# A change to a kernel

A Trainium2 kernel in raw Bass. Each change is traced through the code before it is run; then its result is given, and at the end why.

## The inputs

From the reference program:

~~~python
D_MODEL = 1024
BATCH = 1
SEQ = 256
DEPTH = 2
PLE_DIM = 256
D_FF = 2752
M_HEADS = 4
M_HEAD_DIM = 256
M_WIDTH = M_HEADS * M_HEAD_DIM
M_CHUNK = 64
CONV_K = 4
A_Q_HEADS = 16
A_KV_HEADS = 4
A_HEAD_DIM = 64
A_GROUP = A_Q_HEADS // A_KV_HEADS
A_WIDTH = A_Q_HEADS * A_HEAD_DIM
A_KV_WIDTH = A_KV_HEADS * A_HEAD_DIM
WINDOW = 128
A_BLOCK = 128
EPS = 1e-6
N_IN = 4 * M_WIDTH + 2 * M_HEADS + A_WIDTH + 2 * A_KV_WIDTH + 2 * D_MODEL
D_MIX = D_MODEL
A_DIM = D_MIX // 4
A_GROUPS = 4
A_CHUNK = 128
B_HEAD_DIM = 128
B_DIM = D_MIX // 2
B_HEADS = B_DIM // B_HEAD_DIM
B_CONV = 4
B_CHUNK = 64
C_HEAD_DIM = 64
C_DIM = D_MIX - A_DIM - B_DIM
C_HEADS = C_DIM // C_HEAD_DIM
C_CONFIGS = ((128, 1), (512, 4), (2048, 16))
C_QBLOCK = 128
ROPE_THETA = 10000.0
IN_SIZES = (A_DIM, A_DIM, 3 * B_DIM, B_DIM, B_HEADS, B_HEADS, C_DIM, C_DIM, C_DIM)
D_IN = sum(IN_SIZES)
D_FF_2 = ((8 * D_MODEL // 3 + 127) // 128) * 128
N_EXPERTS = 8
TOP_K = 2
N_DENSE = (DEPTH + 1) // 2
def setup_inputs(seed=0):
    out = dict(first_inputs(seed))
    for name, value in second_inputs(seed + 1).items():
        if name != "x":
            out[name + "_2"] = value
    return out
def setup_inputs(seed=0):
    import zlib
    import numpy as np
    out = dict(_drawn_inputs(seed))
    spreads = {}
    factors = {'ffn1_norm': 2.697,
     'm_conv_b': 8.0,
     'm_igate_b': 46.714,
     'm_out_norm': 3.387,
     'a_q_norm': 8.0,
     'a_k_norm': 6.312,
     'a_sinks': 31.293,
     'ple_norm': 4.234,
     'a_ln_g_2': 26.464,
     'a_ln_b_2': 25.271,
     'a_bs_2': 22.019,
     'b_norm_g_2': 7.558}
    for name, (base, spread) in spreads.items():
        noise = np.random.default_rng([zlib.crc32(name.encode()), seed]).standard_normal(out[name].shape)
        drawn = base * np.exp(spread * noise) if base else spread * noise
        out[name] = __import__('jax').numpy.asarray(drawn.astype(out[name].dtype))
    for name, factor in factors.items():
        out[name] = (out[name] * factor).astype(out[name].dtype)
    return out
~~~

## The kernel

This version passes the check below. Parts that the changes do not touch are left out, as marked.

~~~python
from contextlib import ExitStack, contextmanager
import numpy as np
import concourse.bass as bass
from concourse import mybir
F32 = mybir.dt.float32
F32R = mybir.dt.float32r
U32 = mybir.dt.uint32
ALU = mybir.AluOpType
ACT = mybir.ActivationFunctionType
AX = mybir.AxisListType
P = 128
T = 256
D = 1024
KT = D // P
LAYERS = 2
# ... lines 16 to 18 left out
ALPHA = float((2.0 * LAYERS) ** 0.25)
SLAB = 2048
RAW = 3
SPLIT = 3
WIDE = 256
CHUNKS = 11
# ... lines 25 to 29 left out
EXPERTS = 8
def ffn_stream(parts):
    chunks = [(g, u, d, at, c) for g, u, d, at in parts for c in range(CHUNKS)]
    out = []
    for i, (g, u, d, at, c) in enumerate(chunks):
        out += [((g, u), at, "gu", (c, 0)), ((g, u), at, "gu", (c, 1))]
        if i:
            _, _, d0, at0, c0 = chunks[i - 1]
            out.append((d0, at0, "rows", 2 * P * c0))
    _, _, d0, at0, c0 = chunks[-1]
    return out + [(d0, at0, "rows", 2 * P * c0)]
# ... lines 41 to 58 left out
def layer2_stream(l):
    s = cols("w_in_2", (l,), QKV1, 6)
    for first in (AV1, AU1, CQ1, CK1, CV1, Z1, Z1 + WIDE):
        s += cols("w_in_2", (l,), first, 1)
# ... lines 63 to 71 stand in the diff
        for name, w in (("m_conv_w", 64), ("m_conv_b", 16), ("m_out_norm", 8), ("a_q_norm", 1),
                        ("a_k_norm", 1), ("a_sinks", 16), ("m_igate_b", 1), ("m_fgate_b", 1),
# ... lines 74 to 97 left out
    one = np.zeros((P, N_CONST), np.float32)
# ... lines 99 to 134 left out
class Count:
    def __init__(self, eng, slabs):
        self.eng, self.slabs = eng, slabs
        self.n = {}
        self.block = 0
    def get(self, key):
        return self.n.get(key, 0)
    def add(self, key, k=1):
        self.n[key] = self.get(key) + k
        return self.n[key]
    def at(self, name, value):
        assert value > 0, name
        return value
    def next(self, name, k=1):
        return self.at(name, self.add(("seen", name), k))
    def one(self, name):
        self.add(("made", name))
        return 1
    def own(self, name):
        return self.at(name, self.get(("made", name)))
    def slab(self):
        return self.add("slab") - 1
    def due(self, m):
        out = []
        while self.get("conv") <= min(m, self.slabs - 1):
            out.append(self.add("conv") - 1)
        return out
    def align(self):
        for who in ("act_unit", "dve_unit"):
            if self.get(who) % 2:
                self.add(who)
SEMS = """slab_in0 slab_in1 slab_in2 hi_done lo_done slab_used setup_in setup_done p_in
row_in0 row_in1 var_ready dev_ready sw_in sw_hi sw_ready acc_full g_full t_full u_ready x_hi h_hi ss_ready rinv_ready pr_ready sp_ready ple_mul
act_step dve_step act_full dve_full act_free dve_free
sq_ready std_ready std_taken x2_ready resid sil_ready h_mul h_ready
gate_abs gate_ln rows_ready conv_done qk_ready sqa_ready an_ready
# ... lines 171 to 180 stand in the diff
        def sb(name, width, dt=F32):
            return ctx.enter_context(nc.sbuf_tensor(name, [P, width], dt))
        def ps(name, banks):
            return ctx.enter_context(nc.psum_tensor(name, [P, banks, 512], F32))
        S = {name: ctx.enter_context(nc.semaphore(name)) for name in SEMS}
# ... lines 186 to 189 left out
        U = sb("U", 2 * D)
        x2 = sb("x2", 2 * KT * T, F32R)
        x2m = sb("x2m", 2 * KT * T, F32R)
# ... lines 193 to 198 left out
        ones = sb("ones", T)
# ... lines 200 to 203 left out
        acc = ps("acc", 4)
        actb = ps("actb", 2)
        dveb = ps("dveb", 2)
# ... lines 207 to 209 left out
        ht3 = ht[:, :].rearrange("p (b d) -> p b d", b=2)
        u3 = U[:, :].rearrange("p (b d) -> p b d", b=2)
        gain3 = gain[:, :].rearrange("p (s d) -> p s d", s=2)
        x2v = x2[:, :].rearrange("p (s k t) -> p s k t", s=2, k=KT)
        x2mv = x2m[:, :].rearrange("p (s k t) -> p s k t", s=2, k=KT)
        h2v = x2m[:, 0:2048].rearrange("p (b s k t) -> p b s k t", b=2, s=2, k=2)
        psv = x2m[:, 2048:3072].rearrange("p (s k t) -> p s k t", s=2, k=2)
        ss, rinv_t, mv_t, st_t, dev = nrm[:, 0:2], nrm[:, 2:4], nrm[:, 4:8], nrm[:, 8:32], nrm[:, 32:34]
        def piece(t3, b, dh):
            return t3[:, b, dh * 512:(dh + 1) * 512]
        def asf(ap):
            return ap.bitcast(F32)
        def c1(name, rows=P, first=0, width=None):
            o, w = CONST[name]
            return con[0:rows, o + first:o + first + (width or w)]
# ... lines 225 to 228 left out
        def cut(width, at=None):
            o = off[0] if at is None else at
            if at is None:
                off[0] += width
            assert o + width <= MIXW, (o, width)
            return mix[:, o:o + width]
# ... lines 235 to 272 left out
        X = cut(8 * P, at=12672)
# ... lines 274 to 281 left out
        comb = cut(96, at=17840)
# ... lines 283 to 289 left out
        OT, silz = U[:, 0:1024], U[:, 1024:2048]
        sqo = MT
# ... lines 292 to 297 stand in the diff
        def t2(name, first=0, width=None):
            o, w = CONST2[name]
            return tab[:, o + first:o + first + (width or w)]
# ... lines 301 to 303 left out
        block = ctx.enter_context(nc.Block())
        @block.sync
        def _(sp):
            sp.dma_start(ht3, x_t).then_inc(S["setup_in"], 16)
            sp.dma_start(par[:, :], params).then_inc(S["setup_in"], 16)
            sp.dma_start(con[:, :], const).then_inc(S["setup_in"], 16)
            raw3 = raw[:, :].rearrange("p (r f) -> p r f", r=RAW)
            for r in range(RAW):
                sp.dma_start(raw3[:, r, :], stream[r]).then_inc(S[f"slab_in{r}"], 16)
# ... lines 313 to 324 stand in the diff
        @block.gpsimd
        def _(pool):
            nc.gpsimd.memset(ones[:, :], 1.0)
            nc.gpsimd.memset(eps[:, 0:1], EPS)
# ... lines 329 to 335 stand in the diff
            def mm3(out, lh, ll, rh, rl, start, stop):
                mm(out, lh, rh, start, False)
                mm(out, lh, rl, False, False)
                return mm(out, ll, rh, False, stop)
            def unit(who, freed_by):
                k = c.get(who + "_unit")
                c.add(who + "_unit")
                if (who, k % 2) in owner:
                    name, v = owner[who, k % 2]
                    pe.wait_ge(S[name], c.at(name, v))
                owner[who, k % 2] = (freed_by, c.add(("frees", freed_by)))
                return bank_of[who][:, k % 2, :]
            def slab():
                n = c.slab()
                pe.wait_ge(S["lo_done"], c.at("lo_done", n + 1))
                s = n % SPLIT
                return wh[:, s * SLAB:(s + 1) * SLAB], wl[:, s * SLAB:(s + 1) * SLAB]
# ... lines 353 to 375 left out
            def by_tokens(bank, x, k, b, w, first, width, start, stop):
                h, l = w
                xh, xl = x[:, 0, k, b * P:(b + 1) * P], x[:, 1, k, b * P:(b + 1) * P]
                mm(bank, xh, h[:, first:first + width], start, False)
                mm(bank, xh, l[:, first:first + width], False, False)
                return mm(bank, xl, h[:, first:first + width], False, stop)
# ... lines 382 to 403 left out
            def ffn(chunks):
                c.align()
                def gate_up(k):
                    w = [slab(), None]
                    for b in range(2):
                        bank = unit("act", "h_mul")
                        for i in range(KT):
                            if k == 0 and i % 4 == 0:
                                pe.wait_ge(S["x2_ready"], c.next("x2_ready"))
                            if b == 0 and i == 4:
                                w[1] = slab()
                            m = by_tokens(bank, x2v, i, b, w[i // 4], i % 4 * 512, 512, i == 0, i == KT - 1)
                            if b == 1 and i == 3:
                                m.then_inc(S["slab_used"], 1)
                        m.then_inc(S["slab_used" if b else "g_full"], 1)
                def turn(k):
                    bank = unit("dve", "h_ready")
                    for b in range(2):
                        pe.wait_ge(S["h_mul"], c.next("h_mul"))
                        o = (k % 2) * 512 + b * T
                        for f in range(2):
                            m = pe.transpose(bank[:, f * T + b * P:f * T + (b + 1) * P],
                                             HF[c.block][:, o + f * P:o + (f + 1) * P], c1("ident"))
                    m.then_inc(S["t_full"], 1)
                def down(k):
                    pe.wait_ge(S["h_ready"], c.next("h_ready"))
                    row_tiles(h2v[:, k % 2], 0, k == 0, k == chunks - 1)
                for k in range(chunks):
                    gate_up(k)
                    if k:
# ... lines 434 to 439 stand in the diff
                for k in range(KT):
                    o = k * GATES
                    m = mm3(bank[0:GATES, 0:T], swh[:, o:o + GATES], swl[:, o:o + GATES], x2v[:, 0, k, :], x2v[:, 1, k, :],
                            k == 0, k == KT - 1)
                m.then_inc(S["dve_full"], 1)
# ... lines 445 to 587 left out
            def layer2(l):
# ... lines 589 to 705 left out
                pe.wait_ge(S["yp_ready"], c.next("yp_ready", 3))
                c.add(("frees", "yp_ready"), 2)
                pe.wait_ge(S["ha_ready"], c.at("ha_ready", 8 * layers1 + 2 * (l + 1)))
                for j in range(4):
                    row_tiles(x2mv, 2 * j, j == 0, j == 3)
# ... lines 711 to 717 stand in the diff
            def route():
                pe.wait_ge(S["sw_ready"], c.next("sw_ready"))
                pe.wait_ge(S["x2_ready"], c.at("x2_ready", c.get(("seen", "x2_ready")) + 4))
                bank = unit("dve", "top_logits")
                for b in range(2):
# ... lines 723 to 728 stand in the diff
                layer1(l)
            turn_tokens(ht3)
            if layers2:
                pe.wait_ge(S["tab_in"], 16)
            for l in range(layers2):
                c.block = 1
# ... lines 735 to 741 stand in the diff
                    r, d = m % RAW, m % SPLIT
                    act.wait_ge(S[f"slab_in{r}"], c.at(f"slab_in{r}", 16 * (m // RAW + 1)))
                    if m >= SPLIT:
                        act.wait_ge(S["slab_used"], c.at("slab_used", m - SPLIT + 1))
                    go(wh[:, d * SLAB:(d + 1) * SLAB], raw[:, r * SLAB:(r + 1) * SLAB],
                       ACT.Copy).then_inc(S["hi_done"], c.one("hi_done"))
            def slab():
                n = c.slab()
                ahead(n + 2)
                return n
# ... lines 752 to 760 left out
            def x_hi(b):
# ... lines 762 to 771 left out
                   accum_out=ss[:, b:b + 1]).then_inc(S["ss_ready"], c.one("ss_ready"))
            def roots(b, n):
# ... lines 774 to 779 stand in the diff
                       bias=eps[:, 1:2]).then_inc(S["dev_ready"], c.one("dev_ready"))
            def bank_in(full=None):
                k = c.get("act_unit")
                c.add("act_unit")
                if full is None:
                    act.wait_ge(S["act_full"], c.next("act_full"))
                else:
                    act.wait_ge(S["slab_used"], c.at("slab_used", full + 1))
                return actb[:, k % 2, :]
# ... lines 789 to 796 left out
            def ffn(chunks, scaled, beside=None):
# ... lines 798 to 800 left out
                made = c.get(("seen", "h_mul"))
                for k in range(chunks):
# ... lines 803 to 817 left out
                    act.wait_ge(S["t_full"], c.next("t_full"))
                    go(h2v[:, k % 2, 0], dveb[:, k % 2, :].rearrange("p (f t) -> p f t", f=2),
                       ACT.Copy).then_inc(S["h_hi"], c.one("h_hi"))
                    if k:
                        ahead(n + 5)
                    if beside is not None:
# ... lines 824 to 829 stand in the diff
            def heads_in(dst, tokens=False):
                n = slab()
# ... lines 832 to 958 left out
            def layer2(l):
# ... lines 960 to 1018 left out
                for i in range(2 + 2):
                    if i < 2:
                        nk = i + 1
                        sc = scb2[:, i * 1024:i * 1024 + 4 * nk * P].rearrange("p (h k) -> p h k", h=4)
                        st = small2[:, (i % 2) * 32:(i % 2 + 1) * 32]
# ... lines 1024 to 1035 left out
                load_gain()
                load_gain()
# ... lines 1038 to 1044 stand in the diff
                    c.align()
                    deviations()
# ... lines 1047 to 1050 left out
            def conv_out(j):
                go(QKC[c.block][:, j * 512:(j + 1) * 512], CACC[c.block][:, (j % 2) * 512:(j % 2 + 1) * 512], ACT.Silu).then_inc(S["qk_ready"], c.one("qk_ready"))
# ... lines 1053 to 1061 left out
            if layers2:
                act.dma_start(tab, const2).then_inc(S["tab_in"], 16)
                act.dma_start(gmw, gmlp_w[0]).then_inc(S["gmlp_in"], 16)
                act.wait_ge(S["tab_in"], 16)
                act.wait_ge(S["gmlp_in"], 16)
            for l in range(layers2):
                c.block = 1
# ... lines 1069 to 1075 stand in the diff
                for m in c.due(to):
                    r, d = m % RAW * SLAB, m % SPLIT * SLAB
                    dve.wait_ge(S["hi_done"], c.at("hi_done", m + 1))
                    TT(wl[:, d:d + SLAB], raw[:, r:r + SLAB], asf(wh[:, d:d + SLAB]),
                       ALU.subtract).then_inc(S["lo_done"], c.one("lo_done"))
            def slab():
                n = c.slab()
                ahead(n + 2)
                return n
            def bank_in(full=None):
                k = c.get("dve_unit")
                c.add("dve_unit")
                if full is None:
                    dve.wait_ge(S["dve_full"], c.next("dve_full"))
                else:
                    dve.wait_ge(S["slab_used"], c.at("slab_used", full + 1))
                return dveb[:, k % 2, :]
# ... lines 1093 to 1097 left out
                V.tensor_copy(hi, src).then_inc(S["dve_step"], c.one("dve_step"))
# ... lines 1099 to 1104 left out
            def gain_row():
                row = c.add("row") - 1
                dve.wait_ge(S[f"row_in{row % 2}"], 16 * (row // 2 + 1))
                return gain3[:, row % 2, :]
# ... lines 1109 to 1155 left out
            def layer_norm(turned=True):
# ... lines 1157 to 1159 left out
                for b in range(2):
# ... lines 1161 to 1163 left out
                    st, mv = st_t[:, 12 * b:12 * b + 12], mv_t[:, 2 * b:2 * b + 2]
# ... lines 1165 to 1185 left out
            def ffn(chunks, up_scale, beside=None):
                c.align()
                ahead(c.get("slab") + 2)
                for k in range(chunks):
                    n = c.get("slab")
                    for b in range(2):
                        dve.wait_ge(S["sil_ready"], c.next("sil_ready"))
                        o = (k % 2) * 512 + b * T
                        STT(HF[c.block][:, o:o + T], actb[:, b, T:2 * T], up_scale(k, b), SIL[c.block][:, o:o + T],
                            ALU.mult, ALU.mult).then_inc(S["h_mul"], c.one("h_mul"))
                        ahead(n + 3 + b)
                    c.add("slab", 3 if k else 2)
                    dve.wait_ge(S["h_hi"], c.next("h_hi"))
                    TT(h2v[:, k % 2, 1], dveb[:, k % 2, :].rearrange("p (f t) -> p f t", f=2),
                       asf(h2v[:, k % 2, 0]), ALU.subtract).then_inc(S["h_ready"], c.one("h_ready"))
                    if k:
                        ahead(n + 5)
# ... lines 1203 to 1208 stand in the diff
                n = slab()
                b = bank_in(n)
                if c.get("convs") >= 2:
                    dve.wait_ge(S["qk_ready"], c.at("qk_ready", c.get("convs") - 1))
# ... lines 1213 to 1255 left out
                V.tensor_tensor_scan(F, ones[0:4, :], lf, 0.0, ALU.mult, ALU.add).then_inc(S["dve_step"], c.one("dve_step"))
# ... lines 1257 to 1260 left out
                V.tensor_tensor_scan(M, g, g, 0.0, ALU.max, ALU.max).then_inc(S["dve_step"], c.one("dve_step"))
# ... lines 1262 to 1275 left out
                V.tensor_copy(aks, bank_in()).then_inc(S["dve_free"], c.one("dve_free"))
# ... lines 1277 to 1388 left out
                V.tensor_reduce(st[:, 0:4], sc, AX.X, ALU.max).then_inc(S["dve_step"], c.one("dve_step"))
# ... lines 1390 to 1408 left out
                    V.tensor_reduce(st[:, 12:16], sc, AX.X, ALU.add).then_inc(S["dve_step"], c.one("dve_step"))
# ... lines 1410 to 1421 left out
            def layer2(l):
# ... lines 1423 to 1530 left out
                V.tensor_copy(g4(QD), BC4[:, :, 1, P:T]).then_inc(S["qd_arg"], c.one("qd_arg"))
# ... lines 1532 to 1539 left out
                    V.tensor_copy(c8(Uc, ch), bank_in()).then_inc(S["u_got"], c.one("u_got"))
# ... lines 1541 to 1566 left out
                for j in range(4):
                    slab()
# ... lines 1569 to 1576 stand in the diff
            def norm_gmlp(l):
                g2 = gtok.rearrange("p (s f) -> p s f", s=2)
                st = sm2[:, 20:32]
# ... lines 1580 to 1583 left out
                mv = small2[:, 0:4]
# ... lines 1585 to 1603 left out
            def route():
                b = bank_in()
                lg = comb[:, 0:16]
# ... lines 1607 to 1617 left out
                V.tensor_copy(comb[:, 48:64], ixb[:, :]).then_inc(S["dve_step"], c.one("dve_step"))
# ... lines 1619 to 1624 left out
                TT(comb[:, 40:42], comb[:, 32:34], comb[:, 38:40], ALU.mult).then_inc(S["dve_step"], c.one("dve_step"))
                dve.wait_ge(S["dve_step"], c.own("dve_step"))
                for tt in range(2):
                    TS(comb[:, 64 + 8 * tt:72 + 8 * tt], c1("iota"), comb[:, 48 + 8 * tt:49 + 8 * tt],
                       comb[:, 38 + tt:39 + tt], ALU.is_equal, ALU.mult)
                    last = TS(comb[:, 80 + 8 * tt:88 + 8 * tt], c1("iota"), comb[:, 49 + 8 * tt:50 + 8 * tt],
                              comb[:, 40 + tt:41 + tt], ALU.is_equal, ALU.mult)
                last.then_inc(S["dve_step"], c.one("dve_step"))
# ... lines 1633 to 1638 stand in the diff
                c.align()
                for b in range(2):
                    for dh in range(2):
# ... lines 1642 to 1644 left out
                        TT(s, s, piece(prp.rearrange("p (b d) -> p b d", b=2), b, dh), ALU.mult).then_inc(S["ple_mul"], c.one("ple_mul"))
# ... lines 1646 to 1658 left out
def _launch(inputs, layers1, layers2, bacc, run):
    plan = [x for l in range(layers1) for x in layer1_stream(l)] + \
           [x for l in range(layers2) for x in layer2_stream(l)]
    stream = np.zeros((len(plan), P, SLAB), np.float32)
    for n, (name, at, kind, first) in enumerate(plan):
        w = None if kind == "gu" else inputs[name][at]
        if kind == "cols":
            piece = w[:, first:first + WIDE]
            stream[n].reshape(P, KT, WIDE)[:, :, :piece.shape[1]] = piece.reshape(KT, P, -1).transpose(1, 0, 2)
        elif kind == "gu":
            c, s = first
            for j in range(2):
                piece = inputs[name[j]][at][4 * s * P:4 * (s + 1) * P, WIDE * c:WIDE * (c + 1)]
                stream[n].reshape(P, 4, 2, WIDE)[:, :, j, :piece.shape[1]] = piece.reshape(4, P, -1).transpose(1, 0, 2)
        else:
            piece = w[first:first + 2 * P]
# ... lines 1675 to 1680 stand in the diff
        params[:v.shape[0], PAR[name, l]:PAR[name, l] + v.shape[1]] = v
    def feat(v):
# ... lines 1683 to 1703 left out
    rows_w = np.ascontiguousarray(np.broadcast_to(np.stack(lines)[:, None, :], (len(lines), P, D)))
    const, const2 = constants()
    gm = np.zeros((LAYERS, P, 512 + 512), np.float32)
    for l in range(LAYERS):
        gm[l, :, 0:512] = inputs["a_ws_2"][l].transpose(2, 0, 1).reshape(P, 512)
# ... lines 1709 to 1715 stand in the diff
    }
    nc = bacc.Bacc("TRN2", target_bir_lowering=False, num_devices=1)
# ... lines 1718 to 1722 left out
~~~

## The check

Each version is built for the chip and then run in the instruction-level simulator with its race detector on. The run must end, and the outputs must be finite and agree with the reference within bounds. A version can fail by a data race, a semaphore race, a deadlock, NaN or inf, wrong values, a read of memory that it has not written, or a refusal by the build. The simulator fills memory that was never written with NaN and refuses most reads of bytes that still belong to an earlier tile.

## Change 1, to the kernel above

~~~diff
--- before.py
+++ after.py
@@ -63,9 +63,18 @@
     s += rows("w_out_2", (l,), 4)
     if l == 0:
         s += ffn_stream([("ffn_w_gate_2", "ffn_w_up_2", "ffn_w_down_2", (0,))])
-    else:
-        s += ffn_stream([("moe_w_gate_2", "moe_w_up_2", "moe_w_down_2", (0, e)) for e in range(EXPERTS)])
     return s
+ORDER = (0, 3, 1, 4, 2, 5, 6, 7)
+BLOCKS = tuple(2 if 2 * T // (r + 1) > P else 1 for r in ORDER)
+STEPS = EXPERTS * CHUNKS
+def expert_slabs():
+    out = []
+    for k in range(STEPS + 2):
+        if k < STEPS:
+            out += [(k // CHUNKS, 3 * (k % CHUNKS)), (k // CHUNKS, 3 * (k % CHUNKS) + 1)]
+        if k >= 2:
+            out.append(((k - 2) // CHUNKS, 3 * ((k - 2) % CHUNKS) + 2))
+    return out
 def param_columns():
     at, n = {}, 0
     for l in range(LAYERS):
@@ -171,10 +180,12 @@
 arg_ready w_ready s_ready den_ready hm_ready sqm_ready sigo_ready hm_split sg_ready gated x2m_ready
 sc_masked nmx_ready exp_ready p_ready pt_ready ha_ready psplit_ready out_done
 tab_in gmlp_in gv_arg gv_std top_logits col_ready bc_ready dt_arg dt_ready ec_arg ec_ready g_ready xt_ready x_new ml_ready y_ready
-gelu_ready gv_ready ya_ready yp_ready cqk_ready rope_ready silz_ready qd_arg qd_exp qd_ready rv_ready u_got wt_ready
+eid_ready sel_ready oh_ready oht_ready y_out sc_full sc_done gelu_ready gv_ready ya_ready yp_ready cqk_ready rope_ready silz_ready qd_arg qd_exp qd_ready rv_ready u_got wt_ready
 st_ready o_ready vn_ready top_arg top_exp comb_ready""".split()
-def build(nc, stream, x_t, p_t, params, rows_w, small_w, const, const2, gmlp_w, out, layers1=LAYERS, layers2=LAYERS):
-    n_slabs = stream.shape[0]
+def build(nc, stream, experts, x_t, p_t, params, rows_w, small_w, const, const2, gmlp_w, out, layers1=LAYERS, layers2=LAYERS):
+    n_dense = stream.shape[0]
+    order = expert_slabs() if layers2 == LAYERS else []
+    n_slabs = n_dense + len(order)
     PAR, n_par = param_columns()
     ctx = ExitStack()
     with ctx:
@@ -292,6 +303,14 @@
         scb2 = BC
         ptb2 = qkvc[:, 0:2048]
         sil2, hf2 = DT, AT
+        mx3 = x2m[:, 2048:4096].rearrange("p (s k t) -> p s k t", s=2, k=KT)
+        slots = cut(T, at=2432)
+        rt = cut(1024, at=14720)
+        oh = cut(512, at=10624)
+        oht = cut(1024, at=11648)
+        yb = cut(2 * D, at=12672)
+        perm = cut(32, at=11136)
+        ids = ctx.enter_context(nc.sbuf_tensor("ids", [P, EXPERTS], U32))
         ixb = ctx.enter_context(nc.sbuf_tensor("ixb", [P, 16], U32))
         SCB, PTB, SMALL, SIL, HF, CACC, QKC = ([a, b] for a, b in (
             (scb, scb2), (ptb, ptb2), (small, small2), (sil, sil2), (hf, hf2), (cacc, cacc2), (qkc, qkvc)))
@@ -313,12 +332,19 @@
             def load(n, r):
                 sp.wait_ge(S["lo_done"], n - RAW + 1)
                 sp.dma_start(raw3[:, r, :], stream[n]).then_inc(S[f"slab_in{r}"], 16)
-            turns = n_slabs // RAW
+            turns = n_dense // RAW
             with sp.Fori(1, turns) as i:
                 for r in range(RAW):
                     load(i * RAW + r, r)
-            for n in range(turns * RAW, n_slabs):
+            for n in range(turns * RAW, n_dense):
                 load(n, n % RAW)
+            if order:
+                sp.wait_ge(S["eid_ready"], 1)
+                eid = [sp.value_load(ids[0:1, r:r + 1], min_val=0, max_val=EXPERTS - 1) for r in ORDER]
+                for j, (i, w) in enumerate(order):
+                    n = n_dense + j
+                    sp.wait_ge(S["lo_done"], n - RAW + 1)
+                    sp.dma_start(raw3[:, n % RAW, :], experts[eid[i], w]).then_inc(S[f"slab_in{n % RAW}"], 16)
             sp.wait_ge(S["u_ready"], 4 * (4 * layers1 + 2 * layers2 + (1 if layers1 else 0)))
             sp.dma_start(out, ht3).then_inc(S["out_done"], 16)
             sp.wait_ge(S["out_done"], 16)
@@ -329,7 +355,7 @@
             nc.gpsimd.memset(eps[:, 1:2], EPS_LN).then_inc(S["setup_done"], 1)
         @block.tensor
         def _(pe):
-            c = Count(pe, n_slabs)
+            c = Count(pe, n_dense)
             owner = {}
             def mm(out, lhs, rhs, start, stop):
                 return pe.matmul(out, lhs, rhs, start=start, stop=stop, skip_group_check=True)
@@ -434,6 +460,95 @@
                         down(k - 1)
                     turn(k)
                 down(chunks - 1)
+            def moe():
+                def source(i):
+                    return x2v if i % 2 == 0 else mx3
+                def gate_up(k):
+                    i = k // CHUNKS
+                    w = [slab(), None]
+                    for b in range(BLOCKS[i]):
+                        last = b == BLOCKS[i] - 1
+                        bank = unit("act", "h_mul")
+                        if k % CHUNKS == 0 and b == 0:
+                            pe.wait_ge(S["x2_ready"], c.next("x2_ready", 2 * BLOCKS[i]))
+                        for f in range(KT):
+                            if b == 0 and f == 4:
+                                w[1] = slab()
+                            m = by_tokens(bank, source(i), f, b, w[f // 4], f % 4 * 512, 512, f == 0, f == KT - 1)
+                            if last and f == 3:
+                                m.then_inc(S["slab_used"], 1)
+                        m.then_inc(S["slab_used" if last else "g_full"], 1)
+                def turn(k):
+                    nb = BLOCKS[k // CHUNKS]
+                    bank = unit("dve", "h_ready")
+                    for b in range(nb):
+                        pe.wait_ge(S["h_mul"], c.next("h_mul"))
+                        o = (k % 2) * 512 + b * T
+                        for f in range(2):
+                            m = pe.transpose(bank[:, f * T + b * P:f * T + (b + 1) * P],
+                                             HF[c.block][:, o + f * P:o + (f + 1) * P], c1("ident"))
+                    m.then_inc(S["t_full"], 1)
+                def down(k):
+                    i = k // CHUNKS
+                    pe.wait_ge(S["h_ready"], c.next("h_ready"))
+                    w = slab()
+                    for b in range(BLOCKS[i]):
+                        for dh in range(2):
+                            if k % CHUNKS == 0 and i:
+                                pe.wait_ge(S["sc_done"], c.at("sc_done", 4 * (i - 1) + 2 * b + dh + 1))
+                            for f in range(2):
+                                m = by_tokens(acc[:, 2 * b + dh, :], h2v[:, k % 2], f, b, w, f * D + dh * 512, 512,
+                                              k % CHUNKS == 0 and f == 0, k % CHUNKS == CHUNKS - 1 and f == 1)
+                            if k % CHUNKS == CHUNKS - 1 and b * 2 + dh < 2 * BLOCKS[i] - 1:
+                                m.then_inc(S["acc_full"], 1)
+                    m.then_inc(S["slab_used"], 1)
+                def scatter(i):
+                    pe.wait_ge(S["y_out"], c.next("y_out", 2 * BLOCKS[i]))
+                    if i:
+                        pe.wait_ge(S["sc_done"], c.at("sc_done", 4 * i))
+                    for t in range(2):
+                        for dh in range(2):
+                            for b in range(BLOCKS[i]):
+                                o = (i % 2) * 512 + b * T + t * P
+                                m = mm(acc[:, 2 * t + dh, :], oht[:, o:o + P], yb[:, b * D + dh * 512:b * D + (dh + 1) * 512],
+                                       b == 0, b == BLOCKS[i] - 1)
+                            m.then_inc(S["sc_full"], 1)
+                def turn_onehot(i):
+                    pe.wait_ge(S["oh_ready"], c.next("oh_ready"))
+                    bank = unit("dve", "oht_ready")
+                    for b in range(BLOCKS[i]):
+                        for t in range(2):
+                            m = pe.transpose(bank[:, b * T + t * P:b * T + (t + 1) * P],
+                                             oh[:, t * T + b * P:t * T + (b + 1) * P], c1("ident"))
+                    m.then_inc(S["t_full"], 1)
+                def gather(i, first, count):
+                    n = BLOCKS[i] * P
+                    per = 512 // n
+                    for g in range(first, first + count):
+                        bank = unit("dve", "x2_ready")
+                        for j in range(per):
+                            for t in range(2):
+                                m = mm(bank[:, j * n:(j + 1) * n], ht3[:, t, (g * per + j) * P:(g * per + j + 1) * P],
+                                       oh[:, t * T:t * T + n], t == 0, t == 1)
+                        m.then_inc(S["t_full"], 1)
+                turn_onehot(0)
+                gather(0, 0, 2 * BLOCKS[0])
+                for k in range(STEPS + 2):
+                    if k < STEPS:
+                        gate_up(k)
+                    if k > 2 and (k - 2) % CHUNKS == 0:
+                        scatter((k - 2) // CHUNKS - 1)
+                    if 1 <= k <= STEPS:
+                        turn(k - 1)
+                    if k >= 2:
+                        down(k - 2)
+                    i = k // CHUNKS + 1
+                    if i < EXPERTS and k % CHUNKS == 5:
+                        turn_onehot(i)
+                        gather(i, 0, BLOCKS[i])
+                    if i < EXPERTS and k % CHUNKS == 6:
+                        gather(i, BLOCKS[i], BLOCKS[i])
+                scatter(EXPERTS - 1)
             def small_weights(bank):
                 pe.wait_ge(S["sw_ready"], c.next("sw_ready"))
                 pe.wait_ge(S["x2_ready"], c.next("x2_ready", 4))
@@ -711,7 +826,7 @@
                 turn_tokens(ht3)
                 if l == LAYERS - 1:
                     route()
-                    ffn(CHUNKS * EXPERTS)
+                    moe()
                 else:
                     ffn(CHUNKS)
                     turn_tokens(ht3)
@@ -723,6 +838,15 @@
                     for k in range(KT):
                         m = by_tokens(bank[:, b * 8:b * 8 + 8], x2v, k, b, (swh, swl), 8 * k, 8, k == 0, k == KT - 1)
                 m.then_inc(S["dve_full"], 1)
+                c.add(("seen", "x2_ready"), 4)
+                pe.wait_ge(S["sel_ready"], c.next("sel_ready"))
+                bank = unit("dve", "dve_free")
+                sel = comb[:, 16:32]
+                mm(bank[:, 0:8], t2("causal"), sel[:, 0:8], True, True)
+                mm(bank[:, 8:16], ones[:, 0:P], sel[:, 0:8], True, False)
+                mm(bank[:, 8:16], t2("causal"), sel[:, 8:16], False, True)
+                mm(bank[:, 16:24], ones[:, 0:P], sel[:, 0:8], True, False)
+                mm(bank[:, 16:24], ones[:, 0:P], sel[:, 8:16], False, True).then_inc(S["dve_full"], 1)
             pe.wait_ge(S["setup_done"], c.at("setup_done", 1))
             pe.wait_ge(S["setup_in"], 48)
             for l in range(layers1):
@@ -735,7 +859,7 @@
                 layer2(l)
         @block.scalar
         def _(act):
-            c = Count(act, n_slabs)
+            c = Count(act, n_dense)
             go = nc.scalar.activation
             def ahead(to):
                 for m in c.due(to):
@@ -774,6 +898,7 @@
                 act.wait_ge(S["ss_ready"], c.own("ss_ready"))
                 go(dev[:, b:b + n], ss[:, b:b + n], ACT.Sqrt, bias=eps[:, 0:1]).then_inc(S["dev_ready"], c.one("dev_ready"))
             def deviations():
+                c.add(("seen", "acc_full"), 3)
                 for b in range(2):
                     act.wait_ge(S["var_ready"], c.next("var_ready"))
                     go(dev[:, b:b + 1], mv_t[:, 2 * b + 1:2 * b + 2], ACT.Sqrt,
@@ -824,6 +949,82 @@
                         beside(k)
                 c.add("slab")
                 c.add(("seen", "h_mul"), 2 * chunks)
+            def moe():
+                def oht_copy(i):
+                    k = c.add("dve_unit") - 1
+                    act.wait_ge(S["t_full"], c.next("t_full"))
+                    n = BLOCKS[i] * T
+                    go(oht[:, (i % 2) * 512:(i % 2) * 512 + n], dveb[:, k % 2, 0:n],
+                       ACT.Copy).then_inc(S["oht_ready"], c.one("oht_ready"))
+                def slots_hi(i, first, count):
+                    n = BLOCKS[i] * P
+                    per = 512 // n
+                    x = x2v if i % 2 == 0 else mx3
+                    for g in range(first, first + count):
+                        k = c.add("dve_unit") - 1
+                        act.wait_ge(S["t_full"], c.next("t_full"))
+                        go(x[:, 0, g * per:(g + 1) * per, 0:n], dveb[:, k % 2, :].rearrange("p (k t) -> p k t", k=per),
+                           ACT.Copy).then_inc(S["x_hi"], c.one("x_hi"))
+                def silu(k, b, full):
+                    u = c.add("act_unit") - 1
+                    if full is None:
+                        act.wait_ge(S["g_full"], c.next("g_full"))
+                    else:
+                        act.wait_ge(S["slab_used"], c.at("slab_used", full))
+                    if k >= 2:
+                        act.wait_ge(S["h_mul"], c.at("h_mul", made[0] + muls(k - 2) + min(b, BLOCKS[(k - 2) // CHUNKS] - 1) + 1))
+                    o = (k % 2) * 512 + b * T
+                    go(SIL[c.block][:, o:o + T], actb[:, u % 2, 0:T],
+                       ACT.Silu).then_inc(S["sil_ready"], c.one("sil_ready"))
+                def muls(k):
+                    return sum(BLOCKS[j // CHUNKS] for j in range(k))
+                c.align()
+                made = [c.get(("seen", "h_mul"))]
+                first = c.get("slab")
+                c.slabs = n_slabs
+                oht_copy(0)
+                slots_hi(0, 0, 2 * BLOCKS[0])
+                ahead(first + 2)
+                n = first
+                for k in range(STEPS + 2):
+                    i = k // CHUNKS
+                    if k < STEPS and BLOCKS[i] == 2:
+                        silu(k, 0, None)
+                        ahead(n + 3)
+                        silu(k, 1, n + 2)
+                        ahead(n + 4)
+                    elif k < STEPS:
+                        ahead(n + 3)
+                        silu(k, 0, n + 2)
+                        ahead(n + 4)
+                    if k < STEPS:
+                        n += 2
+                    if 1 <= k <= STEPS:
+                        u = c.add("dve_unit") - 1
+                        w = BLOCKS[(k - 1) // CHUNKS] * P
+                        act.wait_ge(S["t_full"], c.next("t_full"))
+                        go(h2v[:, (k - 1) % 2, 0, :, 0:w], dveb[:, u % 2, :].rearrange("p (f t) -> p f t", f=2)[:, :, 0:w],
+                           ACT.Copy).then_inc(S["h_hi"], c.one("h_hi"))
+                    if k >= 2:
+                        n += 1
+                        ahead(n + 2)
+                    if k >= 2 and (k - 2) % CHUNKS == CHUNKS - 1:
+                        j = (k - 2) // CHUNKS
+                        if j:
+                            act.wait_ge(S["sc_full"], c.at("sc_full", 4 * j))
+                        for b in range(BLOCKS[j]):
+                            for dh in range(2):
+                                if 2 * b + dh < 2 * BLOCKS[j] - 1:
+                                    act.wait_ge(S["acc_full"], c.next("acc_full"))
+                                else:
+                                    act.wait_ge(S["slab_used"], c.at("slab_used", n))
+                                go(yb[:, b * D + dh * 512:b * D + (dh + 1) * 512], acc[:, 2 * b + dh, :],
+                                   ACT.Copy).then_inc(S["y_out"], c.one("y_out"))
+                    if i + 1 < EXPERTS and k % CHUNKS == 5:
+                        oht_copy(i + 1)
+                        slots_hi(i + 1, 0, BLOCKS[i + 1])
+                    if i + 1 < EXPERTS and k % CHUNKS == 6:
+                        slots_hi(i + 1, BLOCKS[i + 1], BLOCKS[i + 1])
             def std512(scale):
                 s = stdbuf()
                 go(s, bank_in(), ACT.Sqrt, bias=eps[:, 0:1], scale=scale).then_inc(S["std_ready"], c.one("std_ready"))
@@ -1038,7 +1239,7 @@
                 if l == LAYERS - 1:
                     act.wait_ge(S["top_arg"], c.next("top_arg"))
                     go(comb[:, 32:34], comb[:, 34:36], ACT.Exp).then_inc(S["top_exp"], c.one("top_exp"))
-                    ffn(CHUNKS * EXPERTS, False)
+                    moe()
                     deviations()
                 else:
                     ffn(CHUNKS, False, lambda k: split_small() if k == 5 else None)
@@ -1069,7 +1270,7 @@
                 layer2(l)
         @block.vector
         def _(dve):
-            c = Count(dve, n_slabs)
+            c = Count(dve, n_dense)
             V = nc.vector
             TT, STT, TS = V.tensor_tensor, V.scalar_tensor_tensor, V.tensor_scalar
             def ahead(to):
@@ -1203,6 +1404,104 @@
                     if beside is not None:
                         beside(k)
                 c.add("slab")
+            def moe():
+                def onehot(i):
+                    n = BLOCKS[i] * P
+                    r = ORDER[i]
+                    for t in range(2):
+                        last = TS(oh[:, t * T:t * T + n], slots[:, 0:n], perm[:, 16 + 8 * t + r:17 + 8 * t + r], None,
+                                  ALU.is_equal)
+                    last.then_inc(S["oh_ready"], c.one("oh_ready"))
+                def slots_lo(i, first, count):
+                    n = BLOCKS[i] * P
+                    per = 512 // n
+                    x = x2v if i % 2 == 0 else mx3
+                    for g in range(first, first + count):
+                        k = c.add("dve_unit") - 1
+                        dve.wait_ge(S["x_hi"], c.next("x_hi"))
+                        TT(x[:, 1, g * per:(g + 1) * per, 0:n], dveb[:, k % 2, :].rearrange("p (k t) -> p k t", k=per),
+                           asf(x[:, 0, g * per:(g + 1) * per, 0:n]), ALU.subtract).then_inc(S["x2_ready"], c.one("x2_ready"))
+                def mul(k, b):
+                    u = c.add("act_unit") - 1
+                    dve.wait_ge(S["sil_ready"], c.next("sil_ready"))
+                    o = (k % 2) * 512 + b * T
+                    TT(HF[c.block][:, o:o + T], actb[:, u % 2, T:2 * T], SIL[c.block][:, o:o + T],
+                       ALU.mult).then_inc(S["h_mul"], c.one("h_mul"))
+                def add_up(i):
+                    r = ORDER[i]
+                    for t in range(2):
+                        if i:
+                            dve.wait_ge(S["sc_done"], c.own("sc_done"))
+                        for dh in range(2):
+                            dve.wait_ge(S["sc_full"], c.next("sc_full"))
+                            STT(piece(u3, t, dh), acc[:, 2 * t + dh, :], perm[:, 8 * t + r:8 * t + r + 1], piece(u3, t, dh),
+                                ALU.mult, ALU.add).then_inc(S["sc_done"], c.one("sc_done"))
+                first = c.get("slab")
+                c.slabs = n_slabs
+                onehot(0)
+                c.add("dve_unit")
+                slots_lo(0, 0, 2 * BLOCKS[0])
+                for t in range(2):
+                    last = TS(u3[:, t, :], ht3[:, t, :], ALPHA, None, ALU.mult)
+                last.then_inc(S["dve_step"], c.one("dve_step"))
+                dve.wait_ge(S["dve_step"], c.own("dve_step"))
+                ahead(first + 2)
+                n = first
+                for k in range(STEPS + 2):
+                    i = k // CHUNKS
+                    if k < STEPS and BLOCKS[i] == 2:
+                        mul(k, 0)
+                        ahead(n + 3)
+                        mul(k, 1)
+                    elif k < STEPS:
+                        ahead(n + 3)
+                        mul(k, 0)
+                    if k > 2 and (k - 2) % CHUNKS == 0:
+                        add_up((k - 2) // CHUNKS - 1)
+                    if k < STEPS:
+                        ahead(n + 4)
+                        n += 2
+                    if 1 <= k <= STEPS:
+                        u = c.add("dve_unit") - 1
+                        w = BLOCKS[(k - 1) // CHUNKS] * P
+                        dve.wait_ge(S["h_hi"], c.next("h_hi"))
+                        TT(h2v[:, (k - 1) % 2, 1, :, 0:w], dveb[:, u % 2, :].rearrange("p (f t) -> p f t", f=2)[:, :, 0:w],
+                           asf(h2v[:, (k - 1) % 2, 0, :, 0:w]), ALU.subtract).then_inc(S["h_ready"], c.one("h_ready"))
+                    if k >= 2:
+                        n += 1
+                        ahead(n + 2)
+                    if i + 1 < EXPERTS and k % CHUNKS == 3:
+                        onehot(i + 1)
+                    if i + 1 < EXPERTS and k % CHUNKS == 5:
+                        c.add("dve_unit")
+                        slots_lo(i + 1, 0, BLOCKS[i + 1])
+                    if i + 1 < EXPERTS and k % CHUNKS == 6:
+                        slots_lo(i + 1, BLOCKS[i + 1], BLOCKS[i + 1])
+                add_up(EXPERTS - 1)
+            def last_norm():
+                g = gain_row()
+                gb = gain_row()
+                dve.wait_ge(S["sc_done"], c.own("sc_done"))
+                for b in range(2):
+                    st, mv = st_t[:, 12 * b:12 * b + 12], mv_t[:, 2 * b:2 * b + 2]
+                    for dh in range(2):
+                        m = V.bn_stats(st[:, 6 * dh:6 * dh + 6], piece(u3, b, dh))
+                    m.then_inc(S["dve_step"], c.one("dve_step"))
+                    dve.wait_ge(S["dve_step"], c.own("dve_step"))
+                    V.bn_aggr(mv, st).then_inc(S["var_ready"], c.one("var_ready"))
+                    dve.wait_ge(S["var_ready"], c.own("var_ready"))
+                    for dh in range(2):
+                        m = STT(piece(ht3, b, dh), piece(u3, b, dh), mv[:, 0:1], g[:, dh * 512:(dh + 1) * 512],
+                                ALU.subtract, ALU.mult)
+                    m.then_inc(S["dve_step"], c.one("dve_step"))
+                    dve.wait_ge(S["dve_step"], c.own("dve_step"))
+                    dve.wait_ge(S["dev_ready"], c.next("dev_ready"))
+                    V.reciprocal(rinv_t[:, b:b + 1], dev[:, b:b + 1]).then_inc(S["dve_step"], c.one("dve_step"))
+                    dve.wait_ge(S["dve_step"], c.own("dve_step"))
+                    for dh in range(2):
+                        h = piece(ht3, b, dh)
+                        STT(h, h, rinv_t[:, b:b + 1], gb[:, dh * 512:(dh + 1) * 512],
+                            ALU.mult, ALU.add).then_inc(S["u_ready"], c.one("u_ready"))
             def of_token(k, b):
                 return rinv_t[:, b:b + 1]
             def conv(j, name, l, tile_count, bias=None):
@@ -1569,8 +1868,8 @@
                 layer_norm()
                 if l == LAYERS - 1:
                     route()
-                    ffn(CHUNKS * EXPERTS, lambda k, b: comb[:, 8 * b + k // CHUNKS:8 * b + k // CHUNKS + 1])
-                    layer_norm(False)
+                    moe()
+                    last_norm()
                 else:
                     ffn(CHUNKS, lambda k, b: 1.0, lambda k: split_small() if k == 5 else None)
                     layer_norm()
@@ -1633,6 +1932,37 @@
                 dve.wait_ge(S["dve_step"], c.own("dve_step"))
                 TT(lg, comb[:, 64:80], comb[:, 80:96], ALU.add).then_inc(S["comb_ready"], c.one("comb_ready"))
                 dve.wait_ge(S["comb_ready"], c.own("comb_ready"))
+                sel = comb[:, 16:32]
+                TS(sel, lg, 0.0, None, ALU.is_gt).then_inc(S["sel_ready"], c.one("sel_ready"))
+                V.tensor_tensor_scan(slots, ones[:, :], ones[:, :], 0.0, ALU.mult, ALU.add)
+                dve.wait_ge(S["sel_ready"], c.own("sel_ready"))
+                b = bank_in()
+                key, rank, among, wh_is, idf = rt[:, 0:8], rt[:, 8:16], rt[:, 64:128], rt[:, 128:192], rt[:, 16:24]
+                of8 = lambda t: t.rearrange("p (a b) -> p a b", a=8)
+                inner = lambda t: t.unsqueeze(1).to_broadcast([P, 8, 8])
+                outer = lambda t: t.unsqueeze(2).to_broadcast([P, 8, 8])
+                STT(key, b[:, 16:24], 8.0, c1("iota"), ALU.mult, ALU.subtract).then_inc(S["dve_step"], c.one("dve_step"))
+                TT(sel, b[:, 0:16], sel, ALU.mult).then_inc(S["dve_free"], c.one("dve_free"))
+                dve.wait_ge(S["dve_step"], c.own("dve_step"))
+                TT(of8(among), inner(key), outer(key), ALU.is_gt).then_inc(S["dve_step"], c.one("dve_step"))
+                dve.wait_ge(S["dve_step"], c.own("dve_step"))
+                V.tensor_reduce(rank, of8(among), AX.X, ALU.add).then_inc(S["dve_step"], c.one("dve_step"))
+                dve.wait_ge(S["dve_step"], c.own("dve_step"))
+                TT(of8(wh_is), inner(rank), outer(c1("iota")), ALU.is_equal).then_inc(S["dve_step"], c.one("dve_step"))
+                dve.wait_ge(S["dve_step"], c.own("dve_step"))
+                TT(of8(among), of8(wh_is), inner(c1("iota")), ALU.mult).then_inc(S["dve_step"], c.one("dve_step"))
+                dve.wait_ge(S["dve_step"], c.own("dve_step"))
+                V.tensor_reduce(idf, of8(among), AX.X, ALU.add).then_inc(S["dve_step"], c.one("dve_step"))
+                dve.wait_ge(S["dve_step"], c.own("dve_step"))
+                V.tensor_copy(ids[:, :], idf).then_inc(S["eid_ready"], c.one("eid_ready"))
+                dve.wait_ge(S["dve_free"], c.own("dve_free"))
+                spread = rt[:, 256:512].rearrange("p (s a b) -> p s a b", s=4, a=8)
+                for q in range(4):
+                    last = TT(spread[:, q], inner(comb[:, 8 * q:8 * q + 8]), of8(wh_is), ALU.mult)
+                last.then_inc(S["dve_step"], c.one("dve_step"))
+                dve.wait_ge(S["dve_step"], c.own("dve_step"))
+                V.tensor_reduce(perm.rearrange("p (s a) -> p s a", s=4), spread, AX.X, ALU.add).then_inc(S["dve_step"], c.one("dve_step"))
+                dve.wait_ge(S["dve_step"], c.own("dve_step"))
             for l in range(layers1):
                 layer1(l)
             if layers1:
@@ -1675,6 +2005,16 @@
             for f in range(2):
                 part = piece[f * P:(f + 1) * P]
                 stream[n, :part.shape[0], f * D:(f + 1) * D] = part
+    slabs = np.zeros((EXPERTS, 3 * CHUNKS, P, SLAB), np.float32)
+    for e in range(EXPERTS):
+        gate, up, down = (inputs[name][0, e] for name in ("moe_w_gate_2", "moe_w_up_2", "moe_w_down_2"))
+        for c in range(CHUNKS):
+            for k in range(2):
+                for j, w in ((0, gate), (1, up)):
+                    piece = w[4 * k * P:4 * (k + 1) * P, WIDE * c:WIDE * (c + 1)]
+                    slabs[e, 3 * c + k].reshape(P, 4, 2, WIDE)[:, :, j] = piece.reshape(4, P, WIDE).transpose(1, 0, 2)
+            piece = down[2 * P * c:2 * P * (c + 1)]
+            slabs[e, 3 * c + 2] = piece.reshape(2, P, D).transpose(1, 0, 2).reshape(P, SLAB)
     PAR, n_par = param_columns()
     params = np.zeros((P, n_par), np.float32)
     def put(name, l, v):
@@ -1709,7 +2049,7 @@
         gm[l, :, 512:768] = inputs["a_ln_g_2"][l][None]
         gm[l, :, 768:1024] = inputs["a_ln_b_2"][l][None]
     arrays = {
-        "stream": stream,
+        "stream": stream, "experts": slabs,
         "x_t": np.ascontiguousarray(inputs["x"][0].reshape(2, P, D).transpose(1, 0, 2)),
         "p_t": np.ascontiguousarray(inputs["p"][:, 0].transpose(0, 2, 1).reshape(LAYERS, 2, P, T).transpose(0, 2, 1, 3)),
         "params": params, "rows_w": rows_w, "small_w": small, "const": const, "const2": const2, "gmlp_w": gm,
~~~

### Trace

1. Hunks, in order.
- Stream: the expert slabs leave `stream`; `ORDER`, `BLOCKS` and `expert_slabs` arrive.
- Semaphores: seven new names. `build` takes `experts`, with `n_slabs = n_dense + len(order)`.
- Buffers: `mx3` in `x2m`; `slots`, `rt`, `oh`, `oht`, `yb`, `perm` in `mix`; a new `ids`.
- SP: eight `value_load`s, then dynamic loads.
- PE: `moe`, and a longer `route` on a second dve bank.
- ACT: `moe`, and `deviations` adds 3 to seen `acc_full`.
- DVE: `moe`, `last_norm`, and a longer `route`.
- Host: `slabs`.

2. Capacity. 256 tokens × 2 give 512 assignments, so rank r holds at most 512/(r+1). `BLOCKS` over `ORDER` = (2,1,2,1,2,1,1,1). Rank 2 has at most 170, two blocks; rank 3 at most 128, one block. `mx3` holds 128 slots and serves i = 1,3,5,7, all one block. It takes x2m 2048:4096, while `h2v` takes 0:2048. No overlap.

3. Route arithmetic. `sel` is 0/1. Columns 0:8 are a prefix sum of block 0; 8:16 are block 0's total plus block 1's prefix; 16:24 are totals. Does a `start` in one bank spoil another group? The Trainium skill's PSUM page says `first_mm` clears the bits of the whole bank, but not the data. Each two-matmul group finishes before the next `start`, so its sum is intact. The values of `t2("causal")` are in lines left out; the formula needs p ≤ i.

4. Ranking. `key` = 8·count − iota is distinct per expert. `among[a,b]` = key[b] > key[a], so `rank` is 0..7; `wh_is[r,e]` selects the expert; `idf` is its number, inside `min_val=0, max_val=7`. `perm` 0:16 holds weights and 16:32 positions, both by rank. `sel` is overwritten only after `bank_in()`, so after PE read it. Every dependent step waits on `dve_step` or `dve_free`. The scan into `slots` counts 1..256; unselected position 0 matches none.

5. Slab order. PE at k=0 takes two slabs, k=1 two, k=2 two plus down(0). `expert_slabs` emits exactly that, and `eid[i]` follows `ORDER`. D_FF_2 is 2816 = 11·256, so the host slices are full.

6. Slab pacing: can it lock? With n consumed, `ahead(n + 3)` needs `slab_used` ≥ n+1. PE posts that at f==3 of the last block, needing only lo of n and n+1, already prepared by `ahead(n + 2)`. `ahead(n + 4)` needs n+2, the end of gate_up. After down, `ahead(n + 2)` on the new n needs slab_used ≥ n, which down's last matmul posts. DVE follows `hi_done` at the same points. The first SP expert load waits for `eid_ready`, posted by DVE in `route` before any expert slab is awaited. Earlier `due` calls stop at n_dense−1 until `c.slabs = n_slabs`. No cycle.

7. Bank counters. PE and DVE `moe` call no `c.align()`, whereas ACT does. Do the parities agree? `route` now draws two dve units on PE and on DVE, not one, so parity is preserved across it where a single unit formerly flipped it. The four-group turn before it is also even. Whether `turn_tokens` and `layer_norm` align first stands in lines left out; ACT's `c.align()` before the other visible `deviations()` fits that. Within moe, each k draws one turn unit, and while a next expert exists k%11==5 adds 1+BLOCKS and 6 adds BLOCKS, identically on three engines. Act units are one per block on all three.

8. Gather. n=256 gives per=2 and four groups; n=128 gives per=4 and two. Both equal `2 * BLOCKS[i]`, the amount waited on in `x2_ready`. At k=5 the second gather unit waits for `oht_ready`, which ACT posts from the earlier t_full. `route` now adds the four seen `x2_ready` that it had only peeked at. `oh` is rewritten at k%11==3, after the previous gathers passed through x_hi. `oht` has two halves; oht_copy(i) follows scatter(i−2) through PE's later t_full.

9. Gate, HF and SIL. silu(k) waits for h_mul through k−2, using `muls(k - 2)`, right for mixed blocks. mul(k) writes HF half k%2; turn(k−2) ran on PE before gate_up(k), whose completion ACT saw before sil_ready. h2v half (k−1)%2 is rewritten after turn(k−1), ahead of down(k−2) on PE: its last reader, down(k−3), is older, and the other half is being read. Clear.

10. Accumulator, first boundary. At k=12 down(10) ends expert 0; ACT copies four pieces and posts y_out 4. At k=13 PE does gate_up(13), scatter(0), turn(12), down(11). scatter waits y_out, and down(11) waits sc_done 1 and 2. DVE does mul(13,0), add_up(0), then `ahead(n + 4)`; PE needs only lo already made to reach scatter. Middle: scatter(1) writes all four banks after sc_done 4. `yb` reuse waits sc_full 4j. Last: down(87) at k=89, y_out 2, scatter(7), add_up(7). Ordered.

11. `acc_full` on ACT. Is the count low if earlier layers on ACT do not count it? Those lines are left out. For every expert but the last, `ahead(n + 2)` just before the copies waits slab_used ≥ n, so down has completed anyway. For expert 7 no slab remains, so piece 0 depends on `acc_full` alone. A low count would let it read early. `deviations` adds 3 per layer norm, matching three signals per four-piece product, which suggests that layer1 keeps its own count; the printed lines do not settle it.

12. Scatter math. oht column b·T+t·P is slot × token; the product with yb gives token rows, weighted by `perm[:, 8*t+r]` and added to ALPHA·ht3. Empty slots are zero columns, hence finite zero. Gathers finish reading `ht3` before `last_norm` rewrites it.

13. `last_norm` uses two gain rows, two var_ready and four u_ready, matching ACT's `deviations` and SP's final count. Each reread of `ht3` or `mv` has a wait.

14. New `mix` ranges: oh 10624:11136, perm to 11168, oht 11648:12672, yb to 14720, rt to 15744, slots 2432:2688. They are mutually disjoint and clear of `comb` at 17840. `DT` and `AT`, which serve as SIL and HF, stand in lines left out. Nothing goes to GpSimd, and matmuls write only PSUM. `ids` adds 32 bytes.

15. No fault follows from the printed lines. The riskiest access is ACT's read of `acc` into `yb`, closed by `ahead(n + 2)` for seven experts and by `act.wait_ge(S["acc_full"], c.next("acc_full"))` for the last. Bank parity and the `mix` overlaps hang on unseen lines. The forecast is that the version will pass, with a data race as the main alternative.

Verdict before the run: it passes the check (chance of passing: 69 in 100).

### Result

The version passed the check. It also gave the right result on a Trainium2 chip.

## Why change 1 passed

A near version deadlocked:

~~~text
DeadlockException: Deadlock detected!
simulate(): machine quiescent with 7 timeline(s) still parked — deadlock:
  Core 0: SP waits for DVE, DVE waits for ACT, ACT waits for SP.
  The program has branches, so an instruction said to be still to come may never run.
  Core 0: SP is stuck at I-99 (TensorLoad, kernel.py:343): eid_ready (Sem183) is 0 and must be >= 1. DVE I-26272 (TensorCopy, kernel.py:1954) would add 1, but comes 55 instructions after I-26178, where DVE is stuck.
[cut]
~~~

From that version to this one:

~~~diff
--- before.py
+++ after.py
@@ -356,5 +356,5 @@
         @block.tensor
         def _(pe):
-            c = Count(pe, n_slabs)
+            c = Count(pe, n_dense)
             owner = {}
             def mm(out, lhs, rhs, start, stop):
@@ -860,5 +860,5 @@
         @block.scalar
         def _(act):
-            c = Count(act, n_slabs)
+            c = Count(act, n_dense)
             go = nc.scalar.activation
             def ahead(to):
@@ -899,4 +899,5 @@
                 go(dev[:, b:b + n], ss[:, b:b + n], ACT.Sqrt, bias=eps[:, 0:1]).then_inc(S["dev_ready"], c.one("dev_ready"))
             def deviations():
+                c.add(("seen", "acc_full"), 3)
                 for b in range(2):
                     act.wait_ge(S["var_ready"], c.next("var_ready"))
@@ -981,4 +982,5 @@
                 made = [c.get(("seen", "h_mul"))]
                 first = c.get("slab")
+                c.slabs = n_slabs
                 oht_copy(0)
                 slots_hi(0, 0, 2 * BLOCKS[0])
@@ -1269,5 +1271,5 @@
         @block.vector
         def _(dve):
-            c = Count(dve, n_slabs)
+            c = Count(dve, n_dense)
             V = nc.vector
             TT, STT, TS = V.tensor_tensor, V.scalar_tensor_tensor, V.tensor_scalar
@@ -1436,4 +1438,5 @@
                                 ALU.mult, ALU.add).then_inc(S["sc_done"], c.one("sc_done"))
                 first = c.get("slab")
+                c.slabs = n_slabs
                 onehot(0)
                 c.add("dve_unit")
~~~

The easiest place to break is the hand-over from dense to expert slabs. SP loads the first expert slab only after `sp.wait_ge(S["eid_ready"], 1)`, and DVE posts that inside `route()`. ACT and DVE convert ahead of use: `slab()` calls `ahead(n + 2)`.

`due` stops at `min(m, self.slabs - 1)`. With `Count(act, n_dense)` and `Count(dve, n_dense)`, the last dense slabs (the `w_out_2` rows, since layer 1 of the second stack now appends nothing more) cannot pull in an expert slab. `c.slabs = n_slabs` in ACT's and DVE's `moe()` lifts the limit: DVE calls `moe()` after `route()`, and ACT, which has no `route()`, first calls `ahead` there after `oht_copy(0)`, whose input PE makes only after DVE's `onehot(0)`.

The near version counted to `n_slabs`. At slab n_dense − 2, `ahead` already asked for slab n_dense. ACT then waits on `slab_in`, whose load SP holds behind `eid_ready`. DVE likely waits on `hi_done` for that slab, most likely at a `slab()` in `for j in range(4)`; the message does not print either wait.

The message gives the circle: SP waits for DVE, DVE for ACT, ACT for SP, with `eid_ready` at 0 and its TensorCopy 55 instructions beyond where DVE is stuck. The rule comes from the code, and the message confirms it.

The PE `Count` edit looks inert, since no printed PE line calls `due`. The `acc_full` line in `deviations` only raises the counts that ACT later waits for, so it does not remove this deadlock.

The trace in hindsight. The forecast was right. Step 6 decided it: "Earlier `due` calls stop at n_dense−1 until `c.slabs = n_slabs`."

False details:
- Step 4, "Every dependent step waits on `dve_step` or `dve_free`": reads of `sel` wait on `sel_ready`, and the scan into `slots` posts nothing.
- Step 7, "each k draws one turn unit": k=0 and k=89 draw none; 1 to 88 do.
- Step 8, "At k=5 the second gather unit waits for `oht_ready`": a one-block expert has one gather there, and turn(5) at k=6 makes that wait for expert 1.
- Step 9, "silu(k) waits for h_mul through k−2": its block 0 waits only for the first block of k−2.

Steps 3, 7, 11 and 14 left doubts on unseen lines; the pass settles them for the simulator run, and the chip result was right.

To carry over. When loads become dependent on a value computed mid-kernel, check that no look-ahead on the engines that produce that value can wait for such a load before the value is posted.
